# A change to a kernel

A Trainium2 kernel in raw Bass. Each change is traced through the code before it is run; then its result is given, and at the end why.

## The inputs

From the reference program:

~~~python
D_MODEL = 1024
BATCH = 1
SEQ = 512
DEPTH = 2
N_EVEN = (DEPTH + 1) // 2
N_ODD = DEPTH // 2
F32 = jnp.float32
NORM_EPS = 1e-6
D_FF = 2816
CONV_WIDTH = 4
LRU_WIDTH = D_MODEL // 2
LRU_BLOCKS = 8
LRU_BLOCK = LRU_WIDTH // LRU_BLOCKS
LRU_C = 8.0
RWKV_WIDTH = D_MODEL // 2
RWKV_HEADS = 8
RWKV_HEAD_DIM = RWKV_WIDTH // RWKV_HEADS
DECAY_RANK = 64
ICLR_RANK = 64
GATE_RANK = 128
RWKV_GN_EPS = 64e-5
SHIFT_WIDTH = 3 * RWKV_WIDTH + DECAY_RANK + ICLR_RANK + GATE_RANK
AB_IN = 2 * LRU_WIDTH + SHIFT_WIDTH
AB_MIX = LRU_WIDTH + RWKV_WIDTH
DN_HEADS = 8
DN_HEAD_DIM = 128
DN_WIDTH = DN_HEADS * DN_HEAD_DIM
DN_CHUNK = 64
C_IN = 4 * DN_WIDTH + 2 * DN_HEADS
kernel_name = 'hybrid_rglru_rwkv7_gdn_macaron'
~~~

The reference program's inputs, by name, type and shape:

~~~text
x: float32 [1, 512, 1024]
ffn_norm: float32 [2, 2, 1024]
ffn_w_gate: float32 [2, 2, 1024, 2816]
ffn_w_up: float32 [2, 2, 1024, 2816]
ffn_w_down: float32 [2, 2, 2816, 1024]
mix_norm: float32 [2, 1024]
final_norm: float32 [1024]
ab_w_in: float32 [1, 1024, 2816]
lru_conv_w: float32 [1, 4, 512]
lru_conv_b: float32 [1, 512]
lru_gate_a_w: float32 [1, 8, 64, 64]
lru_gate_a_b: float32 [1, 512]
lru_gate_x_w: float32 [1, 8, 64, 64]
lru_gate_x_b: float32 [1, 512]
lru_a_param: float32 [1, 512]
rwkv_mu: float32 [1, 1792]
rwkv_w0: float32 [1, 512]
rwkv_w2: float32 [1, 64, 512]
rwkv_a0: float32 [1, 512]
rwkv_a2: float32 [1, 64, 512]
rwkv_g2: float32 [1, 128, 512]
rwkv_k_k: float32 [1, 512]
rwkv_k_a: float32 [1, 512]
rwkv_r_k: float32 [1, 8, 64]
rwkv_ln_w: float32 [1, 512]
rwkv_ln_b: float32 [1, 512]
ab_w_out: float32 [1, 1024, 1024]
c_w_in: float32 [1, 1024, 4112]
dn_conv_w: float32 [1, 4, 3072]
dn_A_log: float32 [1, 8]
dn_dt_bias: float32 [1, 8]
dn_norm: float32 [1, 128]
c_w_out: float32 [1, 1024, 1024]
~~~

## The kernel

This version passes the check below. Parts that the changes do not touch are left out, as marked.

~~~python
from contextlib import ExitStack, contextmanager
import concourse.bass as bass
import numpy as np
from concourse import mybir
ALU = mybir.AluOpType
ACT = mybir.ActivationFunctionType
F32 = mybir.dt.float32
F32R = mybir.dt.float32r
P = 128
SEQ = 512
D_MODEL = 1024
D_FF = 2816
# ... lines 13 to 15 left out
AB_BLOCKS = 22
# ... lines 17 to 53 left out
class Steps:
    def __init__(self, eng, sem):
        self.eng, self.sem, self.base, self.n = eng, sem, 0, 0
    def inc(self, ins):
        ins.then_inc(self.sem, 1)
        self.n += 1
    def wait(self):
        self.eng.wait_ge(self.sem, self.base + self.n)
    def link(self, ins):
        self.inc(ins)
        self.wait()
# ... lines 65 to 106 left out
def hybrid_trunk_kernel(nc, x, params, const, w_gate, w_up, w_down, ab_in, ab_out, lru_a, lru_x,
                        rwkv_wa, rwkv_g, c_in, c_tail, c_out, out, plan=("ffn0", "ab", "ffn1", "ffn2", "c", "ffn3")):
    units, base = [], {}
    for phase in plan:
# ... lines 111 to 122 left out
    norm_of = {phase: n for n, phase in enumerate(plan)}
    n_norms = len(plan) + 1
    norm_cols = []
    for phase in plan:
# ... lines 127 to 132 left out
    with ExitStack() as ctx:
# ... lines 134 to 140 left out
        Q = 4 * SEQ
        X_AT = 0
        H_AT = X_AT + KB * SEQ
        ACT_AT = H_AT + 2 * KB * SEQ
# ... lines 145 to 170 left out
        def par(name, i=0):
            c = PARAMS[name][0] + i
            return PRM[:, c:c + 1]
# ... lines 174 to 191 left out
        acc_clear = sem("acc_clear")
# ... lines 193 to 199 left out
        XC, SIG = quad("XC", ACT_AT), quad("SIG", ACT_AT + Q)
        RG, IG = quad("RG", ACT_AT + 2 * Q), quad("IG", ACT_AT + 3 * Q)
        LA, LU = quad("LA", ACT_AT + 4 * Q), quad("LU", ACT_AT + 5 * Q)
        FACTORS = at("FACTORS", ACT_AT + 4 * Q, [P, 7, 4, SEQ])
        CUM, CPRE = quad("CUM", ACT_AT + 6 * Q), FACTORS[:, 0]
# ... lines 205 to 208 left out
        AL, KN, PINV = quad("AL", ACT_AT + 2 * Q), quad("KN", ACT_AT + 3 * Q), quad("PINV", ACT_AT + 5 * Q)
        T2, BV = quad("T2", ACT_AT + Q), quad("BV", ACT_AT + Q)
        VF, RF = quad("VF", ACT_AT + 9 * Q), FACTORS[:, 6]
        GG, VT = quad("GG", ACT_AT + 3 * Q), quad("VT", ACT_AT + 7 * Q)
# ... lines 213 to 264 left out
        p_ready, low_ready, small_mm, low_read = sem("p_ready"), sem("low_ready"), sem("small_mm"), sem("low_read")
        cum_ready, exp_ready, kk_sq = sem("cum_ready"), sem("exp_ready"), sem("kk_sq")
# ... lines 267 to 279 left out
        mixer_done = {"ab": sem("ab_core_done"), "c": sem("c_core_done")}
# ... lines 281 to 396 left out
        def last_use(eng, phase):
# ... lines 398 to 400 left out
            else:
                eng.wait_ge(*((z_read, AB_BLOCKS) if phase == "ab" else c_z(C_BLOCKS)))
        @block.sync
        def _(sp):
# ... lines 405 to 416 left out
            for phase in plan:
                u0 = base[phase]
# ... lines 419 to 431 left out
                else:
                    count = AB_BLOCKS if phase == "ab" else C_BLOCKS
                    for j in range(count + KB):
                        if phase == "ab" and j == RING:
                            sp.wait_ge(unit_done, u0)
# ... lines 437 to 443 left out
                        if phase == "c" and j == RING:
                            sp.wait_ge(unit_done, u0)
# ... lines 446 to 455 left out
        def _(pe):
# ... lines 457 to 513 left out
            def ffn_down(phase, i, j, first=False):
                c = base[phase] + 2 * FB + 2 * j
                pe.wait_ge(x_ready[j], KB // 2 * (norm_of[phase] + 1) + i)
# ... lines 517 to 531 left out
            def pe_first_u(q, z):
# ... lines 533 to 539 left out
                else:
                    pe.wait_ge(z_read, AB_BLOCKS)
# ... lines 542 to 572 left out
            def mix_out(phase, ready):
                n, c = norm_of[phase], base[phase] + AB_BLOCKS
                def rows_of(m, rows, wait):
                    more = (MORE_HI[:, m - 2], MORE_LO[:, m - 2]) if m in (2, 3) else None
                    unit(BANK[4 + m] if m < 4 else DOWN[m % 2], c + m, 0, (MIX_HI, MIX_LO), rows, rows[0] == 0, rows[-1] == KB - 1,
                         ready=ready if wait else None, at_col=rows[0], done=rows[-1] == KB - 1, weights=more)
# ... lines 579 to 590 left out
            for phase in plan:
# ... lines 592 to 609 left out
                if phase == "ab":
                    n, u0 = norm_of[phase], base[phase]
# ... lines 612 to 699 left out
                    def inside_outer(q, z):
# ... lines 701 to 703 left out
                        for r, a, c in four_ways:
                            cc = slice(c * CHUNK, (c + 1) * CHUNK)
                            mm = pe.matmul(head_block(4 * z + 2, r, c, upper=True), VT[a, b, cc], MKM[z][a, c, :], start=True, stop=True)
                        mm.then_inc(token_mm[z], 1)
                    for q in range(2):
# ... lines 709 to 717 left out
                        else:
# ... lines 719 to 722 left out
                            tokens_turned(4, AL, 0, upper=False, across=False)
# ... lines 724 to 764 left out
                    def key_values(c):
# ... lines 766 to 768 left out
                        for b, r in heads_of:
                            a = crossed(r) if c >= TT else r
                            mm = pe.matmul(BANK[2][r, b * CHUNK:(b + 1) * CHUNK], KT[a, b, cc], VT[a, b, cc], start=True, stop=True)
                        mm.then_inc(state_mm, 1)
                    for c in range(NCHUNK):
# ... lines 774 to 781 left out
                        else:
                            pe.wait_ge(state_ready, c)
                            for b, r in heads_of:
                                mm = pe.matmul(scan_block(b, crossed(r) if b % 2 else r), CPRE[r, b, cc], SH[r, c, b, :], start=True, stop=True)
# ... lines 786 to 821 left out
                if phase == "c":
                    n, u0 = norm_of[phase], base[phase]
                    dense = iter(range(4 * C_BLOCKS))
                    def slot():
# ... lines 826 to 828 left out
                        unit(c_bank(t), u0 + t, 0, H_PARTS, (2 * k, 2 * k + 1), k == 0, k == 3, norm=n if t == 0 else None,
# ... lines 830 to 1052 left out
                    def mixed_rows(m, rows):
# ... lines 1054 to 1058 left out
                        unit(BANK[(0, 1, 3, 6)[m]] if m < 4 else DOWN[m % 2], u0 + C_BLOCKS + m, 0, (C_HI, C_LO), rows, rows[0] == 0,
# ... lines 1060 to 1070 left out
            n = n_norms - 1
# ... lines 1072 to 1086 left out
        def _(act):
            def split_hi(c, i, done=None, dst=None):
                cols = units[c][1]
                act.wait_ge(w_landed[c % RING], 16 * (c // RING + i + 1))
                if done is not None:
                    act.wait_ge(unit_done, done)
                elif fits(c + 4 * i - SPLIT + 1):
                    act.wait_ge(unit_done, c + 4 * i - SPLIT + 1)
                act.activation(WS[:, 0, c % SPLIT, 0:cols] if dst is None else dst, RAW[:, c % RING, 0:cols], ACT.Copy).then_inc(hi_ready, 1)
# ... lines 1096 to 1103 left out
            def residual(n, i, j):
                act.wait_ge(x_ready[j], KB // 2 * n + i + 1)
                square(n, i, j)
                if n < n_norms - 1:
# ... lines 1108 to 1127 left out
            def tokens_copied(dst, b, first, upper, written):
                act.wait_ge(tr_mm, written)
                act.activation(row_by_head(dst[:, b, :]), two_banks(first, upper=upper), ACT.Copy).then_inc(tr_read, 1)
# ... lines 1131 to 1139 left out
            def act_inverse(q):
                tokens_copied((KT, BT)[q], 0, 4, False, 4 * q + 5)
# ... lines 1142 to 1145 left out
                for l in range(1, 4):
                    level_copied(q, 0, l)
                    tokens_copied((KT, BT)[q], l, 2, False, 4 * q + 5 + l)
# ... lines 1149 to 1155 left out
            act.wait_ge(acc_clear, 1)
            act.activation(SMALL[:, 0, :], ACC[:, 0:4], ACT.Square)
            split_hi(0, 0)
            for i in range(KB // 2):
# ... lines 1160 to 1164 left out
                if i == 0:
                    split_hi(1, 0)
# ... lines 1167 to 1171 left out
            split_hi(2, 0)
            for i, j in ((2, 1), (3, 0), (3, 1)):
                square(0, i, j)
            split_hi(3, 0)
            act.activation(SMALL[:, 1, :], PRM[:, 0:4], ACT.Sqrt, scale=0.0)
            for phase in plan:
                if base[phase]:
                    if norm_of[phase] == 1:
                        act.activation(ONES_R[:, :], con("ones"), ACT.Copy).then_inc(ones_split, 1)
                    sum_split(norm_of[phase])
                    split_hi(base[phase] + 2, 0)
                root(norm_of[phase])
                if phase.startswith("ffn"):
                    def up(i, j, first=False):
                        if first and base[phase]:
                            split_hi(base[phase] + 3, 0)
                        elif not first:
                            split_hi(base[phase] + 2 * j + 2, i)
                        ffn_act(phase, i, j)
                        if not first:
                            split_hi(base[phase] + 2 * j + 3, i)
                        ffn_hi(phase, i, j)
                    def down(i, j):
                        for k in range(2):
                            split_next(base[phase] + 2 * FB + 2 * j + 2 + k, i)
                        residual(norm_of[phase] + 1, i, j)
                    def split_next(c, i):
                        if isinstance(i, int):
                            c, i = c + 4 * i, 0
                        if not isinstance(i, int) or c < n_units:
                            split_hi(c, i)
# ... lines 1203 to 1209 left out
                    for j in range(2):
                        split_hi(up_last + 2 * j + 2, 0)
                        ffn_act(phase, i, j)
                        split_hi(up_last + 2 * j + 3, 0)
# ... lines 1214 to 1227 left out
                if phase == "ab":
                    n, u0 = norm_of[phase], base[phase]
                    def sigmoids(k):
                        for b in range(4):
                            act.wait_ge(gate_mm, 4 * k + b + 1)
                            act.activation((RG, IG)[k][:, b, :], aux_bank(4 * k + b)[:, :], ACT.Sigmoid,
                                           bias=par(("lru_gate_a_b", "lru_gate_x_b")[k], b)).then_inc(gate_read, 1)
                    def decays(b):
                        for k in range(2):
                            m = 2 * b + k
                            act.wait_ge(small_mm, m + 1)
                            act.activation((SIG, AL)[k][:, b, :], aux_bank(8 + m)[:, :], ACT.Sigmoid,
                                           bias=par(("rwkv_w0", "rwkv_a0")[k], b)).then_inc(low_read, 1)
                    def conv_start(t):
                        act.wait_ge(z_read, t + 1)
# ... lines 1243 to 1250 stand in the diff
                            act.wait_ge(z_read, t + 1)
                            if t == 14:
                                act.wait_ge(norm_sum_mm, 4)
                            act.activation(ab_place(t), PAD[:, t % 2, 3:3 + SEQ], ACT.Copy,
                                           scale=KEEP[:, ab_mix(t):ab_mix(t) + 1]).then_inc(z_kept, 1)
                        if t >= 18:
# ... lines 1257 to 1261 left out
                        if t == 7:
# ... lines 1263 to 1266 left out
                            for b in range(4):
                                step.inc(act.activation(LA[:, b, :], RG[:, b, :], ACT.Exp, scale=LRU_NSCALE[:, b:b + 1]))
                            for b in range(4):
                                step.inc(act.activation(LU[:, b, :], RG[:, b, :], ACT.Tanh, scale=LRU_SCALE[:, b:b + 1]))
                        if t == 8:
# ... lines 1272 to 1274 left out
                            step.wait()
                            act.activation(CUM[:, :, :], LA[:, :, :], ACT.Square).then_inc(lru_sq, 1)
# ... lines 1277 to 1280 left out
                            act.activation(LU[:, :, :], LU[:, :, :], ACT.Sqrt).then_inc(lru_root, 1)
                        if t == 11:
                            decays(3)
                        if t == 10:
                            act.wait_ge(p_ready, 6)
                            for b in range(4):
                                act.activation(KKSQ[:, b, :], KF[:, b, :], ACT.Square, scale=par("rwkv_k_k", b)).then_inc(kk_sq, 1)
# ... lines 1288 to 1293 stand in the diff
                            act.wait_ge(cum_ready, 1)
                            act.activation(PINV[:, :, :], CUM[:, :, :], ACT.Exp, scale=DECAY_C).then_inc(exp_ready, 1)
                        if t == 15:
                            act.wait_ge(exp_ready, 1)
# ... lines 1298 to 1306 stand in the diff
                    for c in range(NCHUNK):
                        act.wait_ge(solve_mm, c + 1)
                        act.activation(by_pair(GT[:, :, c * CHUNK:(c + 1) * CHUNK]), scan_banks(upper=True), ACT.Copy).then_inc(solve_read, 1)
                        if c in (5, 6):
                            split_hi(u0 + AB_BLOCKS + c - 5, 0)
                    act.wait_ge(out_mm, 4)
                    for m in (2, 3):
                        split_hi(u0 + AB_BLOCKS + m, 0, done=u0 + AB_BLOCKS, dst=MORE_HI[:, m - 2, :])
# ... lines 1315 to 1325 left out
                if phase == "c":
                    n, u0 = norm_of[phase], base[phase]
# ... lines 1328 to 1330 left out
                    def piece():
                        g = next(pieces)
                        t, k = g // 4 - 1, g % 4
                        if k == 0 and 1 <= t < C_BLOCKS:
                            split_hi(u0 + t + 2, 0)
                        if k == 1 and 0 <= t < 24:
# ... lines 1337 to 1340 left out
                            act.activation(c_place(t)[:, :], PAD[:, t % 2, 3:3 + SEQ], ACT.Copy,
                                           scale=par("dn_conv_w", 72 + C_ORDER[t])).then_inc(c_tap.sem, 1)
# ... lines 1343 to 1359 left out
                    def roots(p):
                        if p < 4:
                            act.wait_ge(*c_kn(p + 1))
                            step.inc(act.activation(LNK, KSS, ACT.Ln))
                        if p:
                            act.wait_ge(*c_ov(p))
                            step.inc(act.activation(RN, OV, ACT.Ln))
                        step.wait()
# ... lines 1368 to 1371 left out
                    def heads_back(p):
                        for s in range(2):
                            act.wait_ge(*c_ot_mm(2 * p + s + 1))
                            act.activation(O[:, 2 * p + s, :], banks(s)[2][:, :], ACT.Copy, scale=par("dn_norm")).then_inc(c_o.sem, 1)
# ... lines 1376 to 1513 left out
                    split_hi(u0 + C_BLOCKS + 2, 0, done=u0 + C_BLOCKS, dst=MORE_C_HI[:, 0, :])
                    for g in range(4):
                        piece()
                    split_hi(u0 + C_BLOCKS + 3, 0, done=u0 + C_BLOCKS, dst=MORE_C_HI[:, 1, :])
# ... lines 1518 to 1520 left out
                if phase in ("ab", "c"):
                    c0 = base[phase] + (AB_BLOCKS if phase == "ab" else C_BLOCKS)
                    act.wait_ge(mixer_done[phase], 1)
                    for m in range(KB):
                        if m < 2:
                            split_hi(c0 + m + 4, 0, done=c0 + m + 1)
                        elif m in (4, 5):
                            split_hi(c0 + m + 2, 0)
                        elif m >= 6 and c0 + m + 2 < n_units:
                            split_hi(c0 + m + 2, 0)
                        residual(norm_of[phase] + 1, m // 2, m % 2)
# ... lines 1532 to 1534 left out
        def _(pool):
            def residual(n, i, j):
# ... lines 1537 to 1541 left out
                pool.tensor_tensor(ACC[:, :], ACC[:, :], US[:, j, :], ALU.add).then_inc(acc_ready[j], 1)
            def clear(n):
                if n:
                    pool.wait_ge(sum_ready, n)
                pool.memset(ACC[:, :], 0.0).then_inc(acc_clear, 1)
                pool.wait_ge(acc_clear, n + 1)
            def squares(n):
# ... lines 1549 to 1555 left out
                if 0 < n < n_norms - 1:
                    pool.wait_ge(h_ready[1], KB // 2 * (n + 1))
                    residual(n, KB // 2 - 1, 1)
            def triangle(q, z):
# ... lines 1560 to 1563 left out
                pool.tensor_tensor(w["TM"][:, :, :], w["TT"][:, :, :], half("ident"), ALU.subtract).then_inc(tm_ready[z], 1)
# ... lines 1565 to 1571 left out
            def branch_lo(b):
                pool.wait_ge(ya_hi, b + 1)
                pool.tensor_tensor(YA_LO[:, b, :], GG[:, b, :], YA_HI[:, b, :].bitcast(F32), ALU.subtract).then_inc(ya_lo, 1)
# ... lines 1575 to 1580 left out
            def stage(q, l):
                if l == 1:
                    pool.wait_ge(hi_ready, base["ab"] + AB_BLOCKS)
                    pool.wait_ge(lo_ready, base["ab"] + AB_BLOCKS)
# ... lines 1585 to 1587 left out
                pool.tensor_copy(STAGE[:, 0, :], (KF, AL)[q][:, l, :]).then_inc(staged, 1)
            step = Steps(pool, pool_step)
            clear(0)
            for phase in plan:
                if phase == "ab":
# ... lines 1593 to 1599 left out
                    fold(0, CPRE, 2)
# ... lines 1601 to 1610 left out
                    fold(1, CPRE, 2)
# ... lines 1612 to 1615 left out
                if phase == "c":
                    pool.wait_ge(unit_done, base[phase])
                    pool.memset(XTF_C[:, :, :], 0.0).then_inc(c_xtf_zero.sem, 1)
                    for p in range(HEADS // 2):
# ... lines 1620 to 1624 left out
                        pool.tensor_tensor(C_TM[:, :, :], C_TM[:, :, :], half("ident"), ALU.subtract).then_inc(c_tm.sem, 1)
                        for l in range(1, 5):
                            pool.wait_ge(*c_u_mm(5 * p + l))
                            for s in range(2):
# ... lines 1629 to 1636 left out
                                    pool.tensor_tensor(CS[s]["KDT"][p % 2][:, :, :], CS[s]["KDT"][p % 2][:, :, :], token_cols(KDEC[:, :, h]),
                                                       ALU.mult).then_inc(c_kdt.sem, 1)
                                if l == 4:
                                    pool.wait_ge(*c_vtok(2 * p + s + 1))
                                    pool.wait_ge(*c_sqk(p + 1))
                                    pool.tensor_tensor(CS[s]["RHS"][:, :, 0:P], CS[s]["RHS"][:, :, 0:P], token_cols(SQK[:, s, :]),
# ... lines 1643 to 1649 stand in the diff
        @block.vector
        def _(vec):
            def split_more(c, m, high, low):
                vec.wait_ge(hi_ready, c + m + 1)
                vec.tensor_tensor(low[:, m - 2, :], RAW[:, (c + m) % RING, 0:KB * P], high[:, m - 2, :].bitcast(F32),
                                  ALU.subtract).then_inc(lo_ready, 1)
            def split_lo(c, i):
                cols = units[c][1]
                vec.wait_ge(hi_ready, c + 4 * i + 1)
                vec.tensor_tensor(WS[:, 1, c % SPLIT, 0:cols], RAW[:, c % RING, 0:cols],
                                  WS[:, 0, c % SPLIT, 0:cols].bitcast(F32), ALU.subtract).then_inc(lo_ready, 1)
# ... lines 1661 to 1665 left out
            def residual_add(n, i, j, bank, factor, done):
                vec.wait_ge(unit_done, done)
                vec.scalar_tensor_tensor(X[:, 2 * i + j, :], bank[:, :], factor, X[:, 2 * i + j, :],
                                         ALU.mult, ALU.add).then_inc(x_ready[j], 1)
            def square_added(n, i, j):
# ... lines 1671 to 1675 left out
                vec.tensor_tensor(ACC[:, :], ACC[:, :], US[:, j, :], ALU.add).then_inc(acc_ready[j], 1)
            def residual_split(n, i, j, squares=False):
                q = KB // 2 * n + i
                vec.wait_ge(x_ready[j], q + 1)
                if fits(q):
                    vec.wait_ge(h_ready[j], q)
                w = norm_cols[n] + j + 2 * i
                vec.tensor_scalar(GS[:, j, :], X[:, 2 * i + j, :],
                                  PRM[:, w:w + 1] if isinstance(i, int) else PRM[:, bass.ds(w, 1)],
                                  None, ALU.mult).then_inc(hw_ready[j], 1)
                if squares:
                    square_added(n, i, j)
                vec.wait_ge(hhi_ready[j], q + 1)
                vec.tensor_tensor(H[:, 1, 2 * i + j, :], GS[:, j, :], H[:, 0, 2 * i + j, :].bitcast(F32),
                                  ALU.subtract).then_inc(h_ready[j], 1)
# ... lines 1691 to 1705 left out
            def product_lo(phase, i, j):
                q = ffn_index[phase] * (FB // 2) + i
                vec.wait_ge(ahi_ready[j], q + 1)
                vec.tensor_tensor(A[:, 1, 2 * i + j, :], US[:, j, :], A[:, 0, 2 * i + j, :].bitcast(F32),
                                  ALU.subtract).then_inc(act_ready[j], 1)
# ... lines 1711 to 1728 left out
            for i in range(KB // 2):
                for j in range(2):
                    w = norm_cols[0] + 2 * i + j
                    vec.wait_ge(hhi_ready[j], i + 1)
                    vec.scalar_tensor_tensor(H[:, 1, 2 * i + j, :], X[:, 2 * i + j, :], PRM[:, w:w + 1],
                                             H[:, 0, 2 * i + j, :].bitcast(F32), ALU.mult, ALU.subtract).then_inc(h_ready[j], 1)
# ... lines 1735 to 1738 left out
            vec.wait_ge(acc_clear, 1)
# ... lines 1740 to 1745 left out
            for phase in plan:
                if base[phase]:
                    vec.wait_ge(sum_hi, norm_of[phase])
                    vec.tensor_tensor(SUM_LO[:, :], ACC[:, :], SUM_HI[:, :].bitcast(F32), ALU.subtract).then_inc(sum_lo, 1)
                split_lo(base[phase] + 2 if base[phase] else 3, 0)
                inverse_root(norm_of[phase])
                vec.wait_ge(rstd_ready, norm_of[phase] + 1)
                if phase.startswith("ffn"):
# ... lines 1754 to 1761 left out
                        if not first:
                            split_lo(c + 2 * j + 3, 0 if isinstance(i, int) else i)
                        product_lo(phase, i, j)
                    def down(i, j):
                        c = base[phase] + 2 * FB + 2 * j
                        split_next(c + 2, i)
# ... lines 1768 to 1774 stand in the diff
                        for j in range(2):
# ... lines 1776 to 1781 stand in the diff
                    if phase == before_ab:
                        mu = PARAMS["rwkv_mu"][0]
                        step.inc(vec.tensor_scalar(KEEP[:, :], PRM[:, mu:mu + 14], -1.0, 1.0, ALU.mult, ALU.add))
                        S = [SMALL[:, k, :] for k in range(16)]
                        vec.wait_ge(sp_act, 1)
                        step.link(vec.tensor_scalar(S[2], S[1], 1.0, None, ALU.add))
                        vec.sem_inc(sp_vec, 1)
                        step.link(vec.tensor_scalar(S[4], S[2], 1.0, None, ALU.subtract))
                        step.link(vec.tensor_scalar(S[5], S[4], 0.0, None, ALU.is_equal))
                        step.link(vec.tensor_tensor(S[4], S[4], S[5], ALU.add))
                        step.link(vec.reciprocal(S[6], S[4]))
                        vec.wait_ge(sp_act, 2)
                        step.link(vec.tensor_tensor(S[7], S[3], S[5], ALU.add))
# ... lines 1795 to 1798 left out
                        step.link(vec.tensor_tensor(S[7], S[7], S[8], ALU.add))
# ... lines 1800 to 1803 left out
                if phase == "ab":
                    n, u0 = norm_of[phase], base[phase]
# ... lines 1806 to 1809 left out
                    def z_block(t):
                        if t >= 20:
                            vec.wait_ge(silu_done, t - 19)
                        vec.wait_ge(unit_done, u0 + t + 1)
                        vec.tensor_tensor(PAD[:, t % 2, 3:3 + SEQ], ab_bank(t)[:, :], RSTD[:, :], ALU.mult).then_inc(z_read, 1)
                    def conv(t):
                        pad, dst = PAD[:, t % 2, :], XC[:, t, :]
                        vec.wait_ge(conv_begun, t + 1)
                        for k in (2, 1, 0):
                            ins = vec.scalar_tensor_tensor(dst, pad[:, k:k + SEQ], par("lru_conv_w", 4 * k + t), dst,
                                                           ALU.mult, ALU.add)
# ... lines 1821 to 1824 left out
                    def shift(t):
                        dst = ab_place(t)
                        vec.wait_ge(z_kept, t - 3)
                        vec.scalar_tensor_tensor(dst, PAD[:, t % 2, 2:2 + SEQ], par("rwkv_mu", ab_mix(t)), dst,
                                                 ALU.mult, ALU.add).then_inc(p_ready, 1)
                        vec.wait_ge(p_ready, t - 3)
                    def scan_branch(b):
                        step.link(vec.tensor_tensor_scan(XC[:, b, :], LA[:, b, :], IG[:, b, :], 0.0, ALU.mult, ALU.add))
                    def cumulate(b):
                        vec.wait_ge(low_read, 2 * b + 1)
                        step.inc(vec.tensor_tensor_scan(CUM[:, b, :], CST[:, NCONST - SEQ:NCONST], SIG[:, b, :], 0.0,
                                                        ALU.mult, ALU.add))
                    split_lo(u0 + 3, 0)
                    z_block(0)
                    z_block(1)
                    for t in range(4):
                        split_lo(u0 + t + 4, 0)
# ... lines 1842 to 1845 left out
                    def bonus(b):
                        vec.wait_ge(bon_mm, b + 1)
                        vec.tensor_tensor(BV[:, b, :], aux_bank(24 + b)[:, :], VF[:, b, :], ALU.mult).then_inc(bv_ready, 1)
                    for t in range(6, AB_BLOCKS):
                        if t == AB_BLOCKS - 1:
                            for b in range(4):
                                bonus(b)
# ... lines 1853 to 1858 stand in the diff
                            vec.wait_ge(lru_sq, 1)
                            vec.scalar_tensor_tensor(flat(LU), flat(CUM), 1.0, flat(LU), ALU.add, ALU.mult).then_inc(lru_u2, 1)
                            vec.wait_ge(gate_read, 8)
                            step.link(vec.tensor_tensor(IG[:, :, :], IG[:, :, :], XC[:, :, :], ALU.mult))
                        if t == 10:
                            vec.wait_ge(lru_root, 1)
                            step.link(vec.tensor_tensor(IG[:, :, :], IG[:, :, :], LU[:, :, :], ALU.mult))
# ... lines 1866 to 1872 left out
                        if t == 12:
                            for b in range(4):
                                vec.wait_ge(norm_sum_mm, b + 1)
                                vec.tensor_scalar(KN[:, b, :], aux_bank(16 + b)[:, :], 1e-24, None, ALU.max).then_inc(ss_max, 1)
                        if t == 13:
                            cumulate(2)
# ... lines 1879 to 1886 stand in the diff
                                step.inc(vec.scalar_tensor_tensor(KN[:, b, :], KF[:, b, :], par("rwkv_k_k", b), KN[:, b, :],
                                                                  ALU.mult, ALU.mult))
                            step.wait()
                        if t == 16:
                            vec.wait_ge(cum_ready, 2)
                            for b in range(4):
                                vec.wait_ge(low_read, 2 * b + 2)
                                step.inc(vec.tensor_scalar(T2[:, b, :], AL[:, b, :], -1.0, par("rwkv_k_a", b), ALU.add, ALU.mult))
                            step.wait()
                            step.link(vec.tensor_tensor(AL[:, :, :], AL[:, :, :], KN[:, :, :], ALU.mult))
                        if t == 17:
                            vec.wait_ge(exp_ready, 3)
                            vec.tensor_tensor(CPRE[:, :, :], CPRE[:, :, :], KN[:, :, :], ALU.mult).then_inc(fm_ready, 1)
                        if t == 18:
                            step.link(vec.scalar_tensor_tensor(flat(KF), flat(T2), 1.0, flat(KF), ALU.add, ALU.mult))
                        if t == 19:
                            for b in range(4):
                                vec.scalar_tensor_tensor(T2[:, b, :], RF[:, b, :], par("rwkv_r_k", b), KF[:, b, :],
                                                         ALU.mult, ALU.mult).then_inc(bon_in, 1)
                            vec.tensor_tensor(AL[:, :, :], AL[:, :, :], PINV[:, :, :], ALU.mult).then_inc(fm_ready, 1)
                        if t == 20:
                            step.link(vec.tensor_copy(PEND[:, :, :], CUM[:, :, :].rearrange("p b (c k) -> p b c k", k=CHUNK)[:, :, :, CHUNK - 1]))
                            vec.wait_ge(bon_in, 4)
                            for src, factor in ((RF, CUM), (KF, PINV)):
# ... lines 1911 to 1956 left out
                    for c in range(NCHUNK):
                        if c:
                            g = GT[:, :, c * CHUNK:(c + 1) * CHUNK]
                            vec.wait_ge(predict_mm, c)
                            vec.tensor_tensor(by_pair(g), by_pair(g), scan_banks(), ALU.add).then_inc(predict_added, 1)
                        if c < NCHUNK - 1:
                            kept = BANK[2][:, 0:4 * CHUNK].rearrange("p (b v) -> p b v", v=CHUNK)
                            if c:
# ... lines 1965 to 1967 left out
                                vec.tensor_tensor(SDEC[:, :, :], SDEC[:, :, :], kept, ALU.add).then_inc(kept_read, 1)
# ... lines 1969 to 1973 left out
                            vec.tensor_tensor(SH[:, c + 1, :, :], SDEC[:, :, :],
                                              BANK[3][:, 0:4 * CHUNK].rearrange("p (b v) -> p b v", v=CHUNK),
                                              ALU.subtract).then_inc(state_ready, 1)
                            vec.wait_ge(state_ready, c + 1)
                    for b in range(4):
                        vec.wait_ge(out_mm, b + 1)
                        vec.tensor_tensor(YF[:, b, :], BANK[4 + b][:, :], YI[:, b, :], ALU.add).then_inc(out_read, 1)
                    for b in range(4):
                        vec.wait_ge(mean_mm, b + 1)
                        vec.wait_ge(out_read, b + 1)
                        vec.scalar_tensor_tensor(DF[:, b, :], BANK[b][:, :], -1.0 / CHUNK, YF[:, b, :],
                                                 ALU.mult, ALU.add).then_inc(dev_ready, 1)
                    split_lo(u0 + AB_BLOCKS, 0)
                    split_lo(u0 + AB_BLOCKS + 1, 0)
                    for m in (2, 3):
                        split_more(u0 + AB_BLOCKS, m, MORE_HI, MORE_LO)
                    def mixed_rest(b):
                        vec.wait_ge(mixed_hi, b + 1)
                        vec.tensor_tensor(YB_LO[:, b, :], YF[:, b, :], YB_HI[:, b, :].bitcast(F32),
                                          ALU.subtract).then_inc(mixed_lo, 1)
                    vec.wait_ge(decay_ready, 1)
                    for b in range(4):
                        step.link(vec.tensor_tensor(DF[:, b, :], DF[:, b, :], TMPQ[:, b, :], ALU.mult))
                        step.link(vec.scalar_tensor_tensor(DF[:, b, :], DF[:, b, :], par("rwkv_ln_w", b), BV[:, b, :], ALU.mult, ALU.add))
                        vec.wait_ge(g_mm, b + 1)
                        vec.scalar_tensor_tensor(YF[:, b, :], DF[:, b, :], par("rwkv_ln_b", b), BANK[b][:, :],
                                                 ALU.add, ALU.mult).then_inc(mixed_ready, 1)
# ... lines 2001 to 2006 left out
                if phase == "c":
                    n, u0 = norm_of[phase], base[phase]
# ... lines 2009 to 2013 left out
                    vec.tensor_tensor(CTS[:, 1, :, :], CT[:, :, :], CTS[:, 0, :, :].bitcast(F32), ALU.subtract).then_inc(c_tail_lo.sem, 1)
                    def tail():
                        vec.wait_ge(*c_tail_mm(2))
                        for k in range(2):
                            step.inc(vec.tensor_copy(TL[:, 10 + k], BANK[7][:, 0:64].rearrange("p (t k h) -> p t k h", t=TT, k=2)[:, :, k, :]))
                        step.wait()
                        vec.sem_inc(tail_scaled.sem, 1)
                        db = PARAMS["dn_dt_bias"][0]
                        vec.tensor_tensor(TL[:, 4], TL[:, 11], PRM[:, db:db + HEADS].unsqueeze(1).to_broadcast([P, TT, HEADS]),
                                          ALU.add).then_inc(tail_scaled.sem, 1)
                        vec.wait_ge(*al_act(1))
                        step.link(vec.tensor_scalar(TL[:, 7], TL[:, 6], 1.0, None, ALU.add))
                        vec.sem_inc(al_vec.sem, 1)
                        step.link(vec.tensor_scalar(TL[:, 12], TL[:, 7], 1.0, None, ALU.subtract))
                        step.link(vec.tensor_scalar(TL[:, 13], TL[:, 12], 0.0, None, ALU.is_equal))
                        step.link(vec.tensor_tensor(TL[:, 12], TL[:, 12], TL[:, 13], ALU.add))
                        step.link(vec.reciprocal(TL[:, 14], TL[:, 12]))
                        vec.wait_ge(*al_act(3))
                        step.link(vec.tensor_tensor(TL[:, 15], TL[:, 8], TL[:, 13], ALU.add))
# ... lines 2033 to 2036 left out
                        step.link(vec.tensor_tensor(TL[:, 15], TL[:, 15], TL[:, 16], ALU.add))
# ... lines 2038 to 2045 left out
                    def mixed_rest(h):
                        vec.wait_ge(*c_hi(h + 1))
                        vec.tensor_tensor(C_LO[:, h, :], O[:, h, :], C_HI[:, h, :].bitcast(F32), ALU.subtract).then_inc(c_lo.sem, 1)
                    def piece():
# ... lines 2050 to 2053 left out
                        if k == 0 and 0 <= t < C_BLOCKS:
                            vec.wait_ge(unit_done, u0 + t + 1)
# ... lines 2056 to 2059 left out
                        if k == 1 and 1 <= t < C_BLOCKS:
                            split_lo(u0 + t + 2, 0)
                        if k == 2 and dst is not None:
                            vec.wait_ge(*c_z(t + 1))
                            vec.wait_ge(*c_tap(t + 1))
                            for r in (2, 1):
                                step.wait()
                                step.inc(vec.scalar_tensor_tensor(dst[:, :], pad[:, r:r + SEQ], par("dn_conv_w", 24 * r + C_ORDER[t]),
                                                                  dst[:, :], ALU.mult, ALU.add))
                        if k == 2 and 0 <= t - 26 < 6:
                            gate(t - 26)
                        if k == 3 and dst is not None:
                            step.wait()
                            vec.scalar_tensor_tensor(dst[:, :], pad[:, 0:SEQ], par("dn_conv_w", C_ORDER[t]), dst[:, :],
                                                     ALU.mult, ALU.add).then_inc(c_conv.sem, 1)
                        u = t - 1
                        if k == 3 and 0 <= u < C_BLOCKS:
                            x_ = KQV[u // 6 % 2][u % 6 // 2][u % 2][:, :] if u < 24 else GATE_C[:, u % 4, :]
                            vec.wait_ge(*c_tanh(u + 1))
                            vec.scalar_tensor_tensor(x_, TANH[:, :], 1.0, x_, ALU.add, ALU.mult).then_inc(c_silu.sem, 1)
                    def banks(s):
                        return BANK[2 + 3 * s:5 + 3 * s]
                    def key_norms(p):
# ... lines 2083 to 2085 left out
                        step.link(vec.tensor_scalar(KSS, KEY_SUMS, 4 * EPS, None, ALU.add))
# ... lines 2087 to 2090 left out
                    def query_norms(p):
                        vec.wait_ge(*c_qsq(2 * p + 2))
                        vec.tensor_scalar(QN[p % 2], QUERY_SUMS, 4 * EPS, P * EPS, ALU.add, ALU.mult).then_inc(c_qn.sem, 1)
                    def out_sums(p):
# ... lines 2095 to 2099 left out
                        vec.scalar_tensor_tensor(OV, OSS, 1.0 / P, QN[p % 2], ALU.mult, ALU.add).then_inc(c_ov.sem, 1)
# ... lines 2101 to 2113 left out
                    def decay_differences(p):
                        for s in range(2):
# ... lines 2116 to 2119 left out
                            for j in range(TT):
                                ins = vec.scalar_tensor_tensor(CS[s]["DT"][:, j, :], banks(s)[2][:, j * P:(j + 1) * P],
                                                               GSUM[:, j, h:h + 1], con("future"), ALU.subtract, ALU.min)
                            ins.then_inc(c_dd.sem, 1)
                    def core(p):
# ... lines 2125 to 2130 left out
                        for s in range(2):
# ... lines 2132 to 2134 left out
                            for j, c in enumerate(cols):
                                ins = vec.scalar_tensor_tensor(CS[s]["TT"][:, j, :], b1[:, c], BR2[p % 2][:, s, j:j + 1],
# ... lines 2137 to 2183 left out
                        for s in range(2):
# ... lines 2185 to 2187 left out
                            for k in range(2):
                                ins = vec.scalar_tensor_tensor(CS[s]["MT"][:, k, :], con("ident"), CD[:, k + 1, h:h + 1], b2[:, cols[k]],
                                                               ALU.mult, ALU.subtract)
# ... lines 2191 to 2193 left out
                            vec.tensor_tensor(QQ[s][:, P:SEQ], QQ[s][:, P:SEQ], b1[:, 0:3 * P], ALU.subtract).then_inc(c_qw.sem, 1)
                        piece()
                        for k in range(2):
                            for s in range(2):
# ... lines 2198 to 2200 left out
                                vec.tensor_tensor(CS[s]["NS"][:, k + 1, :], CS[s]["NS"][:, k + 1, :], b2[:, cols[2 + k]],
                                                  ALU.add).then_inc(c_state.sem, 1)
# ... lines 2203 to 2206 left out
                    for g in range(32):
# ... lines 2208 to 2214 left out
                        if g == 29:
# ... lines 2216 to 2219 left out
                            vec.tensor_tensor(TL[:, 18], TL[:, 19], GSUM, ALU.subtract).then_inc(gtok_ready.sem, 1)
# ... lines 2221 to 2231 left out
                    split_more(u0 + C_BLOCKS, 2, MORE_C_HI, MORE_C_LO)
                    for g in range(3):
                        piece()
                    split_more(u0 + C_BLOCKS, 3, MORE_C_HI, MORE_C_LO)
# ... lines 2236 to 2241 left out
                if phase in ("ab", "c"):
                    c0 = base[phase] + (AB_BLOCKS if phase == "ab" else C_BLOCKS)
                    vec.wait_ge(acc_clear, norm_of[phase] + 2)
                    for m in range(KB):
                        bank = BANK[(0, 1, 3, 6)[m]] if phase == "c" and m < 4 else BANK[4 + m] if phase == "ab" and m < 4 else DOWN[m % 2]
                        if m in (4, 5):
                            split_lo(c0 + m + 2, 0)
                        residual_add(norm_of[phase] + 1, m // 2, m % 2, bank, 1.0, c0 + m + 1)
# ... lines 2250 to 2253 left out
                        if norm_of[phase] + 1 < n_norms - 1:
                            residual_split(norm_of[phase] + 1, m // 2, m % 2, squares=True)
            n = n_norms - 1
# ... lines 2257 to 2260 left out
            vec.tensor_tensor(LAST_SUM, LAST_ROOT, BANK[7][:, 0:TT], ALU.add).then_inc(sums_added, 1)
# ... lines 2262 to 2282 left out
~~~

## The check

Each version is built for the chip and then run in the instruction-level simulator with its race detector on. The run must end, and the outputs must be finite and agree with the reference within bounds. A version can fail by a data race, a semaphore race, a deadlock, NaN or inf, wrong values, a read of memory that it has not written, or a refusal by the build. The simulator fills memory that was never written with NaN and refuses most reads of bytes that still belong to an earlier tile.

## Change 1, to the kernel above

~~~diff
--- before.py
+++ after.py
@@ -1243,8 +1243,11 @@
                         act.activation(XC[:, t, :], PAD[:, t % 2, 3:3 + SEQ], ACT.Identity, scale=par("lru_conv_w", 12 + t),
                                        bias=par("lru_conv_b", t)).then_inc(conv_begun, 1)
                     for t in range(1, AB_BLOCKS):
-                        if t < AB_BLOCKS - 2:
+                        if t < AB_BLOCKS - 2 and t != 14:
                             split_hi(u0 + t + 2, 0)
+                        if t == 20:
+                            for b in range(4):
+                                tokens_copied(VT, b, (6, 2)[b // 2], b % 2 == 1, b // 2 * 2 + 2)
                         if t <= 4:
                             conv_start(t - 1)
                         if 4 <= t < 18:
@@ -1288,6 +1291,7 @@
                         if t == 13:
                             act.wait_ge(ss_max, 4)
                             step.link(act.activation(KN[:, :, :], KN[:, :, :], ACT.Ln, scale=float(2.0 ** 20)))
+                            split_hi(u0 + 16, 0)
                             act.activation(KN[:, :, :], KN[:, :, :], ACT.Exp, scale=-0.5,
                                            bias=float(10 * np.log(2.0))).then_inc(inv_norm_ready, 1)
                         if t == 14:
@@ -1298,9 +1302,6 @@
                             act.wait_ge(cum_ready, 2)
                             act.activation(CUM[:, :, :], CUM[:, :, :], ACT.Exp, scale=-DECAY_C).then_inc(exp_ready, 1)
                             act.activation(CPRE[:, :, :], CPRE[:, :, :], ACT.Exp, scale=-DECAY_C).then_inc(exp_ready, 1)
-                        if t == 20:
-                            for b in range(4):
-                                tokens_copied(VT, b, (6, 2)[b // 2], b % 2 == 1, b // 2 * 2 + 2)
                     act.wait_ge(unit_done, u0 + AB_BLOCKS)
                     for q in range(2):
                         act_inverse(q)
@@ -1643,7 +1644,7 @@
                                                        ALU.mult).then_inc(c_v.sem, 1)
                 if phase == "c":
                     pool.wait_ge(*c_silu(C_BLOCKS))
-                if phase in ("ab", "c"):
+                if norm_of[phase] + 1 < n_norms - 1:
                     clear(norm_of[phase] + 1)
                 else:
                     squares(norm_of[phase] + 1)
@@ -1768,7 +1769,7 @@
                         residual_add(norm_of[phase] + 1, i, j, DOWN[j], 0.5, c + 4 * i + 2)
                         split_next(c + 3, i)
                         if norm_of[phase] + 1 < n_norms - 1:
-                            residual_split(norm_of[phase] + 1, i, j)
+                            residual_split(norm_of[phase] + 1, i, j, squares=True)
                     for j in range(2):
                         up(0, j, base[phase], first=j == 0)
                     with vec.Fori(1, FB // 2 - 1) as i:
@@ -1776,6 +1777,8 @@
                             up(i, j, base[phase])
                     for j in range(2):
                         up(FB // 2 - 1, j, base[phase] + 4 * (FB // 2 - 1))
+                    if norm_of[phase] + 1 < n_norms - 1:
+                        vec.wait_ge(acc_clear, norm_of[phase] + 2)
                     with vec.Fori(0, KB // 2 - 1) as i:
                         for j in range(2):
                             down(i, j)
@@ -1853,6 +1856,8 @@
                         z_block(t)
                         if t < AB_BLOCKS - 2:
                             split_lo(u0 + t + 2, 0)
+                        if t == 14:
+                            vec.tensor_tensor(CPRE[:, :, :], CUM[:, :, :], SIG[:, :, :], ALU.subtract).then_inc(cum_ready, 1)
                         if t < 18:
                             shift(t)
                         if t == 9:
@@ -1879,8 +1884,6 @@
                             cumulate(3)
                             step.wait()
                             vec.sem_inc(cum_ready, 1)
-                        if t == 14:
-                            vec.tensor_tensor(CPRE[:, :, :], CUM[:, :, :], SIG[:, :, :], ALU.subtract).then_inc(cum_ready, 1)
                         if t == 15:
                             vec.wait_ge(inv_norm_ready, 1)
                             for b in range(4):
~~~

### Trace

1. The diff in order.
 - ACT, top of the `t` loop: `split_hi(u0 + 16, 0)` is skipped at t=14; the four `tokens_copied(VT, ...)` move to the front of t=20 (VT, banks 6 and 2, `tr_mm`, `tr_read`).
 - ACT, t=13: `split_hi(u0 + 16, 0)` goes between Ln and Exp on KN (WS, RAW, `hi_ready`).
 - ACT, t=20 tail: the old copies go.
 - Pool: the choice of `clear` or `squares` now depends on the norm index (ACC, `acc_clear`, `acc_ready`).
 - Vector: FFN `residual_split` gets `squares=True`, and a wait on `acc_clear` precedes the down loop.
 - Vector: CPRE = CUM - SIG moves ahead of `shift(14)` (`cum_ready`).

2. Is any split lost or reordered? At t=12 unit 14 is split, at t=13 units 15 and then 16, at t=14 none, at t=15 unit 17. So `hi_ready` still rises in unit order, once per unit, and `split_lo(u0 + 16)` in Vector's t=14 finds its count.

3. Can the early split block? It waits for `w_landed` and `unit_done` of u0+16-SPLIT+1; SPLIT is in lines left out. By then ACT has passed `z_read` 14, which followed `unit_done` u0+14. The only operation it overtakes is the Exp that raises `inv_norm_ready`. Vector asks for that at t=15, after `z_block(14)` and `z_block(15)`, so units 13 and 14 need not wait for it through Vector. The Ln's `step.link` still waits before the Exp reads KN, and Copy changes no KN data.

4. Can the VT copies at t=20 deadlock? What they overtake is the t=20 work under `if t >= 18:`. `z_block(20)` needs `silu_done` 1 and `z_block(21)` needs 2, from t=18 and t=19, both before the copies. The last in-loop split, unit 21, is issued at t=19. So PE can reach unit 21 and `z_read` 22 without ACT's t=20 work under `if t >= 18:`. The order of `tr_read` increments is unchanged. PE's lines around the V transposes are partly left out; nothing printed makes them need the third silu.

5. Did the moved work's `z_read` wait protect VT? VT is at ACT_AT+7Q; CPRE is at 4Q, PINV 5Q, CUM 6Q, VF 9Q and RF 10Q. None of these overlaps VT. Each copy still waits for its `tr_mm` count of 2 or 4, so its PSUM source is finished. Earlier tenants of 7Q may be in lines left out; the printed lines show no conflict.

6. Pool with n_norms = 7: ffn0, ab, ffn1, ffn2, c give next norms 1 to 5, all below 6, so `clear(1)` to `clear(5)`; ffn3 gives 6 and keeps `squares(6)`. The ab wait of `norm_of + 2` = 3 in the passing code requires one clear per norm, which the new sequence keeps: 1, 2, 3 and so on.

7. Does Vector add before the clear? In ffn0 it waits for `acc_clear` 2 before `down`; `clear(1)` waits for `sum_ready` 1, a product of the current norm, which precedes the ups. No cycle forms. In ffn2, norm 3, the value is 5, from `clear(4)`. The order holds.

8. Is each square added exactly once? Pool's `squares` used to add them and no longer runs for these norms. `Fori(0, KB // 2 - 1)` runs i=0, 1, 2; row 3 must come in the lines left out after the `before_ab` block. Both adders raise `acc_ready[j]` once. ACT's `residual` issues the square before its later work, so Vector's wait for it inside `residual_split` precedes `hhi_ready` without a circle.

9. Can `square_added` take a loop register? Its waits are left out; `residual_split` handles a register explicitly through `bass.ds`, and the printed add indexes only `US[:, j, :]`, free of i. The operands are SBUF fp32, legal on Vector. In ffn3 `squares=True` is not reached because 6 < 6 is false.

10. CPRE: at t=13 `cumulate(3)`, `step.wait()` and `sem_inc` complete before it, and `low_read` 7 covers SIG. CPRE shares 4Q with LA: ACT's Square of LA was ordered through `lru_sq` at t=9, and the scans of LA on Vector use `step.link`. The Trainium skill says Vector needs a semaphore for read-after-write; `step.wait()` is it. `cum_ready` still goes 1 then 2, and ACT rewrites CUM only at 2. `shift(14)` supplied nothing CPRE reads.

11. No fault follows from the printed lines. The riskiest new access is Vector's add into ACC during FFN down, closed by `vec.wait_ge(acc_clear, norm_of[phase] + 2)`. What stays open are left-out lines for VT's earlier tenants and the counts in `square_added`. The forecast is a pass.

Verdict before the run: it passes the check (chance of passing: 82 in 100).

### Result

The version passed the check.

## Why change 1 passed

A near version read memory that it had not written, or went out of bounds:

~~~text
RuntimeError: Attempt to read data for sbuf tensor SIG_63 (id: 20) accessed memory that's potentially conflicting with
  - T2_78 (line 140, 
~~~

From that version to this one:

~~~diff
--- before.py
+++ after.py
@@ -1857,4 +1857,6 @@
                         if t < AB_BLOCKS - 2:
                             split_lo(u0 + t + 2, 0)
+                        if t == 14:
+                            vec.tensor_tensor(CPRE[:, :, :], CUM[:, :, :], SIG[:, :, :], ALU.subtract).then_inc(cum_ready, 1)
                         if t < 18:
                             shift(t)
@@ -1883,10 +1885,4 @@
                             step.wait()
                             vec.sem_inc(cum_ready, 1)
-                            for b in range(4):
-                                vec.wait_ge(low_read, 2 * b + 2)
-                                step.inc(vec.tensor_scalar(T2[:, b, :], AL[:, b, :], -1.0, par("rwkv_k_a", b), ALU.add, ALU.mult))
-                            step.wait()
-                        if t == 14:
-                            vec.tensor_tensor(CPRE[:, :, :], CUM[:, :, :], SIG[:, :, :], ALU.subtract).then_inc(cum_ready, 1)
                         if t == 15:
                             vec.wait_ge(inv_norm_ready, 1)
@@ -1897,4 +1893,8 @@
                         if t == 16:
                             vec.wait_ge(cum_ready, 2)
+                            for b in range(4):
+                                vec.wait_ge(low_read, 2 * b + 2)
+                                step.inc(vec.tensor_scalar(T2[:, b, :], AL[:, b, :], -1.0, par("rwkv_k_a", b), ALU.add, ALU.mult))
+                            step.wait()
                             step.link(vec.tensor_tensor(AL[:, :, :], AL[:, :, :], KN[:, :, :], ALU.mult))
                         if t == 17:
~~~

`SIG` and `T2` are one region under two names: `quad("SIG", ACT_AT + Q)` and `quad("T2", ACT_AT + Q)`. The rule comes from the code and the message: the last read under the name `SIG` must come before the first write under `T2`.

That last printed read is the CPRE subtraction, `CUM[:, :, :], SIG[:, :, :], ALU.subtract`, in Vector's t=14 pass. In this version T2 is first written at t=16, after `vec.wait_ge(cum_ready, 2)`. The count reaches 2 only when the subtraction completes, because `vec.sem_inc(cum_ready, 1)` at t=13 supplied the first unit. So SIG is finished with before T2 replaces it.

The near version wrote T2 inside t=13, just after `cumulate(3)`. One iteration later the subtraction read SIG from bytes now owned by T2. The message names that pair, `SIG_63` and `T2_78`; it does not print the reading instruction, but of the printed reads of `SIG` only this subtraction follows the T2 writes on Vector. Moving the subtraction ahead of `shift(14)` would not have cured it, since t=14 still follows t=13; the later T2 block does.

The near version was not run on the chip. By the code its subtraction would follow the overwriting T2 write on Vector.

The trace in hindsight. The forecast was right. Step 10 came nearest: it counts `cum_ready` as 1 then 2 and sees that `low_read` 7 covers SIG. It omits that T2 occupies SIG's bytes, so the overwrite at t=16 and its `cum_ready` 2 wait were never examined; step 11 ranks the ACC add as riskiest instead. 

Step 4 (the silu passes), step 5 (earlier tenants of 7Q), steps 8 and 9 (`square_added`'s waits, row 3) and step 10's remark on `shift(14)`, whose `ab_place` is not printed, rested on left-out lines. The pass settles in the simulator the VT tenants and the `square_added` counts; it settles nothing about the chip.

To carry over. When a read or write moves between iterations of a software-pipelined loop, list every name whose bytes overlap, and check that the old name's last read completes, by a wait or an explicit drain, before the new name's first write.
